# A change to a kernel

A Trainium2 kernel in raw Bass. Each change is traced through the code before it is run; then its result is given, and at the end why.

## The inputs

From the reference program:

~~~python
D_MODEL = 1024
BATCH = 1
SEQ = 128
DEPTH = 2
DEC_BATCH = 1
DEC_SEQ = 512
PAST_LEN = 128
GRID_W = 64
EPS = 1e-6
ROPE_THETA = 10000.0
QBLOCK = 128
NEG_INF = -1e30
NA_HEADS = 6
NA_DH = 64
NA_WIN_R = 8
NA_WIN_C = 16
NA_QB = NA_WIN_C
NA_KB = 2 * NA_WIN_C
NA_WIDTH = NA_HEADS * NA_DH
POOL_WINDOWS = (2, 4, 8, 16)
POOL_G = 64
POOL_WIDTH = POOL_G * len(POOL_WINDOWS)
MLA_HEADS = 6
MLA_NOPE = 64
MLA_ROPE = 32
MLA_QK = MLA_NOPE + MLA_ROPE
MLA_V = 64
MLA_Q_RANK = 256
MLA_KV_RANK = 128
MLA_WIDTH = MLA_HEADS * MLA_V
MIX_WIDTH = NA_WIDTH + POOL_WIDTH + MLA_WIDTH
IN_SPLITS = (NA_WIDTH, NA_WIDTH, NA_WIDTH, POOL_WIDTH, MLA_Q_RANK, MLA_KV_RANK, MLA_ROPE)
IN_WIDTH = sum(IN_SPLITS)
PEER_HEADS = 8
PEER_NKEYS = 128
PEER_NEXP = PEER_NKEYS * PEER_NKEYS
PEER_DKEY = 128
PEER_TOPK = 16
PEER_TOK_BLOCK = 128
kernel_name = 'hybrid_flow_backbone_step'
~~~

The reference program's inputs, by name, type and shape:

~~~text
x_prompt: float32 [1, 128, 1024]
x_sample: float32 [1, 512, 1024]
c: float32 [1, 1024]
cache_nat_k: float32 [1, 2, 128, 6, 64]
cache_nat_v: float32 [1, 2, 128, 6, 64]
cache_mla_ckv: float32 [1, 2, 128, 128]
cache_mla_krope: float32 [1, 2, 128, 32]
c_ctx: float32 [1024]
w_mod: float32 [2, 1024, 6144]
b_mod: float32 [2, 6144]
norm1: float32 [2, 1024]
norm2: float32 [2, 1024]
w_in: float32 [2, 1024, 1824]
na_q_norm: float32 [2, 64]
na_k_norm: float32 [2, 64]
na_rel_bias: float32 [2, 6, 15, 31]
pool_w: float32 [2, 4, 64, 64]
pool_scale: float32 [2, 256]
mla_cq_norm: float32 [2, 256]
mla_ckv_norm: float32 [2, 128]
mla_w_uq: float32 [2, 256, 6, 96]
mla_w_ukv: float32 [2, 128, 6, 128]
mla_q_norm: float32 [2, 96]
mla_k_norm: float32 [2, 96]
w_out: float32 [2, 1024, 1024]
peer_wq: float32 [2, 1024, 1024]
peer_subkeys: float32 [2, 2, 128, 64]
peer_u: float32 [2, 16384, 1024]
peer_v: float32 [2, 16384, 1024]
~~~

## The kernel

This version passes the check below. Parts that the changes do not touch are left out, as marked.

~~~python
import numpy as np
import concourse.bass as bass
from concourse import mybir
from contextlib import ExitStack
P = 128
D = 1024
KC = D // P
LAYERS = 2
NB = 5
CTX = NB
NKB = NB + 1
GRID_W, ROWS, STRIP = 64, 8, 16
EPS = 1e-6
HEADS = 6
DH = 64
# ... lines 16 to 21 left out
PH, NKEYS, TOPK = 8, 128, 16
# ... lines 23 to 30 left out
CHUNK.update(A=("in", 0, WIDTH), B=("in", WIDTH, WIDTH), C=("in", 2 * WIDTH, WIDTH),
             D=("in", 3 * WIDTH, POOL_W + QR), E=("in", 3 * WIDTH + POOL_W + QR, KVR + ROPE),
             P0=("pool", 0, 0), P1=("pool", 1, 0), o0=("out", 0, 512), o1=("out", 512, 512),
             q0=("q", 0, 512), q1=("q", 512, 512))
SLOTS = 2
GROUP = ((0,), (1, 2, 3, 4))
TAILS = ((0,), (1,), (2, 3, 4))
# ... lines 38 to 44 stand in the diff
def key_blocks(kind, b):
    if b == 0:
        return [0]
    if kind == "mla":
# ... lines 49 to 59 left out
class Steps:
    def __init__(self, sem, steps):
        self.sem, self.no = sem, {step: i + 1 for i, step in enumerate(steps)}
    def at(self, step):
# ... lines 64 to 66 left out
class Slots:
    def __init__(self, full, turns):
        self.full, self.n = full, len(full)
        self.turns, self.no = turns, {key: i for i, key in enumerate(turns)}
    def slot(self, key):
        return self.no[key] % self.n
    def before(self, key):
        i = self.no[key]
        return self.turns[i - self.n] if i >= self.n else None
    def fills(self, key):
        return self.full[self.slot(key)]
    def filled(self, key):
        return self.fills(key), self.no[key] // self.n + 1
class Banks:
    def __init__(self, full, free):
        self.full, self.free, self.n = full, free, len(full)
        self.at, self.turn, self.prior = {}, {}, {}
        self.latest, self.count = [None] * self.n, [0] * self.n
        self.empty_from = [-1] * self.n
    def place(self, key, n, now, until):
        spots = [(i,) for i in range(self.n)] if n == 1 else [(0, 1), (2, 3)]
        spots = [s for s in spots if all(self.empty_from[i] <= now for i in s)]
        assert spots, ("no bank is empty", key, now)
# ... lines 90 to 92 left out
        self.at[key], self.turn[key] = best, self.count[lead]
        self.prior[key] = [p for p in dict.fromkeys(self.latest[i] for i in best) if p is not None]
        for i in best:
            self.latest[i], self.empty_from[i] = key, until
    def lead(self, key):
        return self.at[key][0]
    def before(self, key):
        return self.prior[key]
# ... lines 101 to 104 left out
    def filled(self, key):
        return self.full[self.lead(key)], self.turn[key]
    def freed(self, key):
        return self.free[self.lead(key)], self.turn[key]
def chunk_of(step):
# ... lines 110 to 112 left out
    if kind == "pr":
# ... lines 114 to 121 left out
def cost(step):
    kind = step[0]
    if kind == "pr":
        return {"D": 7.0, "E": 2.4}.get(step[1], 5.3)
    if kind == "q":
        return 1.8 * len(TAILS[step[2]])
    if kind == "pd":
        return 7.0 if step[2] else 0.5
    return {"mrow": 7.0, "nT": 1.8, "tu": 0.7, "ct": 0.7, "cq": 0.4, "up": 2.0, "uT": 1.3, "ck": 0.3, "kp": 1.3,
            "kT": 1.3, "py": 0.4, "s": 1.0, "pt": 1.0, "pv": 0.6, "ot": 1.8, "o": 8.8}.get(kind, 0.2)
def modulation(l, first, last):
    out = []
    for m in range(first, last):
        out += [("mrow", l, m)]
        out += [("mcol", l, m)] * (m not in (4, 5, 10, 11))
    return out
def norm1(l, g):
    blocks, out = GROUP[g], []
    if g:
        out += [("lx", l, b) for b in blocks[:2]]
    for i in range(len(blocks) + 1):
        if i < len(blocks):
            out += [("nx", "n1", l, blocks[i])]
        if i:
            out += [("nT", "n1", l, blocks[i - 1])]
            out += [("lx", l, b) for b in blocks[i + 1:i + 2] if g]
    return out
def heads_of_prompt(l):
    b = 0
    return [("pr", "A", l, b), ("pr", "B", l, b), ("sc", "A", l, b), ("pr", "C", l, b), ("tu", "A", l, b),
            ("sc", "B", l, b), ("pr", "D", l, b), ("tu", "B", l, b), ("sc", "D", l, b), ("pr", "E", l, b),
            ("cq", l, b), ("sc", "E", l, b), ("up", l, b), ("ck", l, b), ("us", l, b), ("kp", l, b), ("uT", l, b),
            ("kv", l, b), ("pd", l, 0, 0), ("py", l, 0, b), ("ks", l, b), ("pd", l, 0, 1), ("py", l, 1, b),
            ("kT", l, b)]
def heads_of_sample(l):
    blocks, out = GROUP[1], []
    n = len(blocks)
    for ch in "AB":
        for i in range(n + 2):
            if 1 <= i <= n:
                out += [("sc", ch, l, blocks[i - 1])]
            if i < n:
                out += [("pr", ch, l, blocks[i])]
            if 1 <= i <= n:
# ... lines 166 to 194 stand in the diff
        out += [("py", l, g, b) for b in blocks]
    return out
# ... lines 197 to 206 stand in the diff
def items_of(kind, blocks):
    return [(kind, b, h) for b in blocks for h in range(HEADS)]
def tail(l, t):
    blocks, out = TAILS[t], []
    n = len(blocks)
    out += [("ot", l, blocks[0])]
    for i in range(n + 1):
        if i < n:
            out += [("o", l, blocks[i], 0), ("o", l, blocks[i], 1)]
        if i:
            out += [("nT", "n2", l, blocks[i - 1])]
        if i < n:
            out += [("nx", "n2", l, blocks[i])]
        if i + 1 < n:
            out += [("ot", l, blocks[i + 1])]
    out += [("q", l, t, h) for h in range(PH)]
    return out
def blend(main, other):
    out, j = [], 0
    for i, step in enumerate(main):
        out += [step]
        while j < len(other) and (j + 1) * len(main) <= (i + 1) * len(other):
            out += [other[j]]
            j += 1
    return out + other[j:]
def row_steps(first, end):
    out = []
    for r in range(first, end):
        out += [("row", r)]
        past = r - V_LAG - 2
        if past >= 0 and past % BLOCK_ROWS == BLOCK_ROWS - 1:
            out += [("fin", past // BLOCK_ROWS), ("st", past // BLOCK_ROWS)]
    return out
def weave(first, end, mixer):
    total = sum(cost(s) for s in mixer)
    out, i, done, n = [], 0, 0.0, end - first
    for step in row_steps(first, end):
        out += [step]
        if step[0] != "row" or step[1] % TOPK == TOPK - 1:
            continue
        share = total * (step[1] - first + 1) / n
        while i < len(mixer) and done + cost(mixer[i]) / 2 <= share:
            done += cost(mixer[i])
            out += [mixer[i]]
            i += 1
    return out + mixer[i:]
def prompt_mixer(l):
# ... lines 254 to 277 stand in the diff
    if kind == "vec":
        return [(("vec", step[1]), 1, step), (("subk", step[1]), 1, step)]
    if kind == "mrow":
        return [(("r", step[1], step[2]), 1, step)]
# ... lines 282 to 285 left out
    if kind == "pr":
# ... lines 287 to 291 left out
    if kind == "cq":
        return [(("cqt", *step[1:]), 1, step)]
    if kind == "ck":
        return [(("ckt", *step[1:]), 1, step)]
    if kind == "up":
        return [(("uq", *step[1:]), 2, ("us", *step[1:]))]
    if kind == "kp":
        return [(("ukv", *step[1:]), 2, ("kv", *step[1:]))]
    if kind in ("uT", "kT"):
        return [(("qmt" if kind == "uT" else "kmt", *step[1:], part), 1, step) for part in range(2)]
# ... lines 302 to 307 left out
    if kind == "pt":
# ... lines 309 to 318 left out
    if kind == "fin":
        l, b = divmod(step[1], NB)
        return [(("g", 1, l, b, j), 1, step) for j in range(2)]
    if kind == "row" and step[1] % TOPK == TOPK - 1 and step[1] // TOPK + 3 < UNITS:
        return [(("score", step[1] // TOPK + 3), 1, ("row", step[1] + 1))]
    if kind == "top":
        return [(("score", step[1]), 1, step)]
    if kind == "score":
        return [(step, 1, ("row", 0))]
    return []
def build(nc, x_prompt, x_sample, c, c_ctx, cache_nat_k, cache_nat_v, cache_mla_ckv, cache_mla_krope,
          w_mod, b_mod, norm1, norm2, w_in, na_q_norm, na_k_norm, rel_bias, pool_w, pool_scale, mla_cq_norm,
# ... lines 331 to 334 left out
    with ExitStack() as ctx:
        def sb(name, free, dt=f32, parts=P):
            return ctx.enter_context(nc.sbuf_tensor(name, [parts, free], dt))
        sems = {}
        def sem(name):
            if name not in sems:
                sems[name] = ctx.enter_context(nc.semaphore(name))
            return sems[name]
        def family(name, n):
            return [sem(f"{name}{i}") for i in range(n)]
        XP = sb("x_prompt_block", D)
        HO = sb("h_or_mixed", NB * D)
# ... lines 347 to 355 stand in the diff
        block_sum = sb("block_sum", D)
        gate_rows = sb("gate_rows", 2 * D, parts=2)
        rows = [sb(f"vec_rows{l}", P) for l in range(LAYERS)]
        skT = [sb(f"subkeys_t{l}", 2 * NKEYS) for l in range(LAYERS)]
# ... lines 360 to 381 left out
        idx_st = sb("experts", 4 * TOPK, u32)
        gate_st = sb("gates", 4 * TOPK)
        dots = sb("dots", 2 * TOPK)
        gel = sb("gelu_dots", 2 * TOPK)
# ... lines 386 to 397 stand in the diff
        mixed = hT
        def chunk_view(no, n=512):
            s = no % SLOTS
            return WR[:, s * KC * 512:(s + 1) * KC * 512].rearrange("p (k n) -> p k n", k=KC)[:, :, 0:n]
# ... lines 402 to 404 left out
        qm_S = ML[0:QK, 0:3072].rearrange("p (h t) -> p h t", h=HEADS)
        km_S = ML[0:QK, 3072:6912].rearrange("p (h t) -> p h t", h=HEADS)
        v_mla_S = ML[:, 6912:8832].rearrange("p (b h e) -> p b h e", b=5, h=HEADS)
# ... lines 408 to 417 left out
            return tile[:, :, i * P:(i + 1) * P]
        u_ring = [RI[:, i * D:(i + 1) * D] for i in range(U_RING)]
        v_ring = [RI[:, (U_RING + i) * D:(U_RING + i + 1) * D] for i in range(V_RING)]
        xn1 = [SC[:, D * i:D * (i + 1)] for i in range(2)]
# ... lines 422 to 430 stand in the diff
        mod_row = SC[0:2, 2560:3072]
        o_T = SC[:, 0:D].rearrange("p (k t) -> p k t", k=KC)
        gated = SC[:, 2048:2560]
        tk, t_o = {}, 512
# ... lines 435 to 439 left out
        assert t_o == 1283
# ... lines 441 to 448 left out
        def of_unit(unit):
            return slice(unit % 4 * TOPK, (unit % 4 + 1) * TOPK)
        plan = whole_order()
        when = {step: i for i, step in enumerate(plan)}
        assert len(when) == len(plan)
        def of_kind(*kinds):
            return [s for s in plan if s[0] in kinds]
        banks = Banks(family("bank_full", 4), family("bank_free", 4))
        for i, step in enumerate(plan):
            for key, n, until in fills_of(step):
                banks.place(key, n, i, when[until])
# ... lines 460 to 466 left out
        stat_turns, qn_turns, sq_turns = [], [], []
        for step in plan:
            kind = step[0]
            if kind == "nx" or kind == "pr" and step[1] != "C":
                stat_turns += [step[1:]]
            elif kind in ("up", "kv"):
                stat_turns += [("uq" if kind == "up" else "ukv", *step[1:])]
            if kind == "pr" and step[1] != "C" or kind in ("up", "kv"):
                sq_turns += [stat_turns[-1]]
            if kind == "sc":
                qn_turns += [step[1:]]
# ... lines 478 to 484 stand in the diff
        lat_turns = [("uq" if s[0] == "cq" else "ukv", *s[1:]) for s in of_kind("cq", "ck")]
        ot_turns = [s[1:] for s in of_kind("ot")]
        n2_turns = [s[1:] for s in of_kind("nx") if s[1] == "n2"]
        def prior(turns, key, n=1):
# ... lines 489 to 495 stand in the diff
                    "uq": ("qmt", l, b, 1), "ukv": ("kmt", l, b, 1)}[k]
        def stat_cols(tile, key, n):
            s = 8 * stats.slot(key)
            return tile[:, s:s + n]
        def item_name(i):
            return items[i][1:]
        def last_part(item):
            return ("pt", *item, len(turn_parts(*item[1:3])) - 1)
        def turned_by_dve(item, part):
            return item[1] == "mla" and item[2] > 0 and part == 0
        chunks, chunk_end = [], {}
        for step in plan:
# ... lines 508 to 511 left out
                chunk_end[ch] = step
        chunk_no = {ch: i for i, ch in enumerate(chunks)}
        next_chunk = {chunk_end[ch]: i + SLOTS for i, ch in enumerate(chunks) if i + SLOTS < len(chunks)}
        ends = [when[chunk_end[ch]] for ch in chunks]
# ... lines 516 to 522 stand in the diff
        k_out, v_out, latent_out, y_out = (sem(n) for n in ("k_out", "v_out", "latent_out", "y_out"))
        x_stored = family("x_stored", 4)
        setup = sem("setup")
        ROWS_CLEARED, IDENT_CLEARED, IDENTITY, SKT_CLEARED, IOTA_I, SET_UP = 2, 3, 5, 7, 8, 9
        silu_done, vec_cols = sem("silu_done"), sem("vec_cols")
        mod_ready = Steps(sem("mod_cols_ready"), [s for s in of_kind("mcol") if s[2] in (3, 9)])
        squares = Steps(sem("squares_ready"), [k for k in sq_turns if k[0] in ("A", "B", "uq", "ukv")])
# ... lines 530 to 532 left out
        keys_scaled = Steps(sem("keys_scaled"), of_kind("ks"))
        gained = Steps(sem("gain_applied"), [k for s in plan for k in (
            [s[1:]] if s[0] == "sc" and s[1] != "D" else [("uq", *s[1:])] if s[0] == "us" else
            [("ukv", *s[1:])] if s[0] == "ks" else [])])
        roped = Steps(sem("roped"), [("uq" if s[0] == "us" else "ukv", *s[1:]) for s in of_kind("us", "ks")
                                     if 1 <= s[2] < NB])
        rope_step = sem("rope_step")
        pool_in_ready = Steps(sem("pool_in_ready"), [s[2:] for s in of_kind("pr") if s[1] == "D"])
        rope_keys = Steps(sem("rope_keys_copied"), [s[2:] for s in of_kind("pr") if s[1] == "E"])
        values_ready = Steps(sem("mla_values_ready"), [s[1:] for s in of_kind("kp")])
        assembled = Steps(sem("keys_assembled"), [s[1:] for s in of_kind("kv")])
        biased_items = [s[1:] for s in items if s[2] == "na" and s[3] > 0]
        bias_added = Steps(sem("bias_added"), biased_items)
        mask_added = Steps(sem("mask_added"), biased_items)
        maxima = Steps(sem("maxima_ready"), [s[1:] for s in items])
# ... lines 548 to 550 left out
        sum_gated = sem("peer_sum_gated")
        u_in, v_in = family("u_row_in", U_RING), family("v_row_in", V_RING)
        u_done, v_done, tokens_ready = sem("u_rows_done"), sem("v_rows_done"), sem("tokens_ready")
        idx_ready, gelu_ready, weights_ready = sem("experts_ready"), sem("gelu_ready"), sem("expert_weights_ready")
# ... lines 555 to 560 stand in the diff
            if step[0] == "mrow":
                return banks.filled(("r", *step[1:]))
            if step[0] == "pr":
                return banks.filled(step[1:])
            return banks.filled(step)
        def rows_scaled(key):
# ... lines 567 to 569 left out
            if k == "ukv":
                return keys_scaled.done(("ks", l, b))
# ... lines 572 to 578 left out
        def _(sp):
# ... lines 580 to 594 left out
            def load_vectors(l):
                if l == 0:
                    sp.wait_ge(setup, ROWS_CLEARED)
                for a, n, src in ((V_BMOD, 48, b_mod[l]), (V_N1, KC, norm1[l]), (V_N2, KC, norm2[l]),
# ... lines 599 to 604 left out
            def load_prompt():
                sp.dma_start(XP[:, :], x_prompt).then_inc(xp_in, 16)
            def load_gains(l):
                if l:
                    sp.wait_ge(mask_added.sem, mask_added.at([k for k in biased_items if k[0] == l - 1][-1]))
                    sp.wait_ge(*banks.filled(("pv", l - 1, "na", NB - 1)))
# ... lines 611 to 621 left out
            def load_cached(l):
                if l:
                    sp.wait_ge(*banks.filled(("pv", l - 1, "na", NB - 1)))
# ... lines 625 to 628 left out
            def load_to_norm(l, b):
# ... lines 630 to 633 left out
                    sp.wait_ge(*banks.filled(("o", l, 0, 1)))
                    sp.wait_ge(*banks.filled(("n2", l, 0, 1)))
                if l:
                    sp.wait_ge(x_stored[b - 1], 16)
# ... lines 638 to 643 stand in the diff
                sp.wait_ge(*banks.filled(("ukv", l, CTX)))
                sp.wait_ge(*roped.done(("ukv", l, NB - 1)))
                for h in range(HEADS):
                    for r in range(ROWS):
# ... lines 648 to 651 left out
            def store_keys(ch, l, b):
                if ch == "B" and b == 0:
                    sp.wait_ge(*gained.done(("B", l, 0)))
                    sp.dma_start(new_k[l], qn(("B", l, 0))[:, 0:WIDTH]).then_inc(k_out, 16)
                if ch == "E" and b == 0:
                    sp.wait_ge(*gained.done(("E", l, 0)))
                    sp.dma_start(new_ckv[l], qn(("E", l, 0))[:, 0:KVR]).then_inc(latent_out, 16)
                    sp.wait_ge(*rope_keys.done((l, 0)))
                    sp.dma_start(new_krope[l], krope[:, 0:ROPE]).then_inc(latent_out, 16)
# ... lines 661 to 664 left out
            def store_block(n):
                l, b = divmod(n, NB)
# ... lines 667 to 669 left out
                if l == 0:
                    sp.dma_start(x_mid[(b - 1) * P:b * P, :], xb(b)).then_inc(x_stored[b - 1], 16)
                else:
                    dst = y_prompt if b == 0 else y_sample[(b - 1) * P:b * P, :]
                    sp.dma_start(dst, xb(b)).then_inc(y_out, 16)
            does = {"w0": first_weights, "lv": load_vectors, "lxp": load_prompt, "lg": load_gains,
                    "k0": load_constants, "lc": load_cached, "lx": load_to_norm, "lX": load_x, "lb": load_bias,
                    "sc": store_keys, "pr": store_values, "st": store_block}
            for step in plan:
# ... lines 679 to 682 left out
            sp.wait_ge(y_out, 16 * NB)
            sp.wait_ge(k_out, 16 * LAYERS)
            sp.wait_ge(v_out, 16 * LAYERS)
            sp.wait_ge(latent_out, 32 * LAYERS)
            for i in range(4):
                sp.wait_ge(x_stored[i], 16)
        @block.gpsimd
        def _(pool):
# ... lines 691 to 703 left out
            def rstd(key, n, mul, add):
                pool.wait_ge(*stats.filled(key))
                if stats.before(key):
                    pool.wait_ge(*rows_scaled(stats.before(key)))
                g.tensor_scalar(stat_cols(stp, key, n), stat_cols(stat, key, n), mul, add,
                                ALU.mult, ALU.add).then_inc(stat_biased, 1)
                pool.wait_ge(stat_biased, rstd_ready.at(key))
# ... lines 711 to 714 left out
            def project(ch, l, b):
                if ch != "C":
                    n, mul, add = {"A": (HEADS, 1.0, DH * EPS), "B": (HEADS, 1.0 / DH, EPS),
                                   "D": (1, 1.0 / QR, EPS), "E": (1, 1.0 / KVR, EPS)}[ch]
                    rstd((ch, l, b), n, mul, add)
            def queries_up(l, b):
                rstd(("uq", l, b), HEADS, 1.0, QK * EPS)
            def keys_up(l, b):
                rstd(("ukv", l, b), HEADS, 1.0 / QK, EPS)
            def rope(key):
                if not 1 <= key[2] < NB:
                    return
                b, done = key[2], roped.at(key)
# ... lines 728 to 730 left out
                for s in range(2):
                    src = v.rearrange("p h (a s i) -> p h a s i", a=2, s=2)[:, :, :, 1 - s, :]
                    dst = turned.rearrange("p h (a s i) -> p h a s i", a=2, s=2)[:, :, :, s, :]
# ... lines 734 to 742 left out
                g.tensor_tensor(v, v, turned, ALU.add).then_inc(roped.sem, 1)
                pool.wait_ge(*roped.done(key))
            def rope_queries(l, b):
                rope(("uq", l, b))
            def rope_keys_of(l, b):
                rope(("ukv", l, b))
            def gather(table, ring, row_in, row_done, row):
                n = len(ring)
                if row >= n:
                    pool.wait_ge(row_done, row - n + 1)
                col = row // TOPK % 4 * TOPK + row % TOPK
                g.indirect_dma_start(ring[row % n], None, table,
                                     bass.IndirectOffsetOnAxis(ap=idx_st[:, col:col + 1], axis=0),
                                     ).then_inc(row_in[row % n], 16)
            def row_u(row):
                if row % TOPK == 0:
                    pool.wait_ge(idx_ready, row // TOPK + 1)
                gather(peer_u, u_ring, u_in, u_done, row)
            def expert_row(r):
                if r == 0:
                    for row in range(U_RING):
                        row_u(row)
                v = r - V_LAG + V_RING
                if 0 <= v < ALL_ROWS:
                    gather(peer_v, v_ring, v_in, v_done, v)
                if r + U_RING < ALL_ROWS:
                    row_u(r + U_RING)
            does = {"nx": norm, "pr": project, "up": queries_up, "kv": keys_up, "us": rope_queries,
                    "ks": rope_keys_of, "row": expert_row}
            for step in plan:
# ... lines 773 to 775 left out
        def _(sc):
# ... lines 777 to 781 left out
            def stat_free(key):
                if stats.before(key):
                    sc.wait_ge(*rstd_ready.done(stats.before(key)))
            def norm(k, l, b):
                key = (k, l, b)
# ... lines 787 to 798 stand in the diff
                else:
                    sc.wait_ge(xn_in[(b - 1) % 2], 16 * (2 * l + (b - 1) // 2 + 1))
                    src, junk = xn1[(b - 1) % 2], HO[:, b * D:(b + 1) * D]
                a_.activation(junk, src, ACT.Square, accum_out=stat_cols(stat, key, 1)).then_inc(stats.fills(key), 1)
            def mod_row_evac(l, m):
                key = ("r", l, m)
                sc.wait_ge(*banks.filled(key))
                if m in (4, 5, 10, 11):
                    at = (m % 2) * 512 + (D if m > 5 else 0)
                    dst = gate_rows[:, at:at + 512]
# ... lines 809 to 842 left out
            def turn(ch, l, b):
                key = (ch + "t", l, b)
                dst = block_cols(b, qn_P, qn_S) if ch == "A" else block_cols(b, kn_P, kn_S)
# ... lines 846 to 858 left out
            def latent_queries(l, b):
                key = ("cqt", l, b)
                latent_free(("uq", l, b))
                sc.wait_ge(*banks.filled(key))
                for j in range(2):
                    ins = a_.activation(lat_T[:, j, :], bank(key)[:, j * P:(j + 1) * P], ACT.Copy,
                                        scale=cols[:, V_CQ + j:V_CQ + j + 1])
                ins.then_inc(banks.frees(key), 1)
            def queries_up(l, b):
                key = ("uq", l, b)
# ... lines 869 to 872 left out
            def heads_evac(name, l, b, tile):
                for part, (h0, h1) in enumerate(((0, 4), (4, 6))):
                    key = (name, l, b, part)
                    sc.wait_ge(*banks.filled(key))
                    a_.activation(tile[:, h0:h1, :],
                                  bank(key)[0:QK, 0:(h1 - h0) * P].rearrange("p (h t) -> p h t", h=h1 - h0),
# ... lines 879 to 885 stand in the diff
                heads_evac("kmt", l, b, block_cols(b, km_P, km_S))
            def latent_keys(l, b):
                key = ("ckt", l, b)
                latent_free(("ukv", l, b))
                sc.wait_ge(*banks.filled(key))
                a_.activation(lat_T[:, 0, :], bank(key)[:, 0:P], ACT.Copy).then_inc(banks.frees(key), 1)
            def values(l, b):
                key = ("ukv", l, b)
# ... lines 894 to 899 left out
            def key_squares(l, b):
                key = ("ukv", l, b)
# ... lines 902 to 904 left out
            def pooled(l, grp, g):
                key = ("pd", l, grp, g)
                if g:
                    sc.wait_ge(*banks.filled(("py", l, 0, GROUP[grp][-1])))
                elif grp:
                    sc.wait_ge(*banks.filled(("kmt", l, CTX, 1)))
                    sc.wait_ge(*roped.done(("ukv", l, NB - 1)))
                else:
                    sc.wait_ge(*stats.filled(("ukv", l, 0)))
# ... lines 914 to 919 left out
            def exponentials(l, kind, b, h):
# ... lines 921 to 925 left out
                if h == 0 and rss.before(rkey):
                    sc.wait_ge(*inv_ready.done(rss.before(rkey)))
                sc.wait_ge(*maxima.done(item))
                at = HEADS * rss.slot(rkey) + h
                src = bank(key) if n <= 512 else wide(key)
                a_.activation(prob[i % 2][:, 0:n], src[:, 0:n], ACT.Exp, bias=nmax[:, i % 2:i % 2 + 1],
                              accum_out=rsum[:, at:at + 1]).then_inc(banks.frees(key), 1)
            def turn_probs(l, kind, b, h):
                item = (l, kind, b, h)
                i = item_no[item]
                for part, (lo, hi) in enumerate(turn_parts(kind, b)):
                    if not turned_by_dve(item, part):
                        key = ("pt", *item, part)
# ... lines 939 to 950 left out
                    a_.activation(o_T[:, 4 * part:4 * part + 4, :], bank(key).rearrange("p (k t) -> p k t", k=4),
                                  ACT.Copy).then_inc(banks.frees(key), 1)
            def queries_evac(l, t, h):
# ... lines 954 to 964 stand in the diff
                sc.wait_ge(top_ready, unit + 1)
                a_.activation(tk["ex"], tk["tv"], ACT.Exp, bias=tk["nmx"],
                              accum_out=tk["sum"]).then_inc(gexp_ready, 1)
            def gelu(unit):
                e = unit % 2
                sc.wait_ge(u_done, (unit + 1) * TOPK)
                a_.activation(gel[:, e * TOPK:(e + 1) * TOPK], dots[:, e * TOPK:(e + 1) * TOPK],
                              ACT.Gelu_apprx_tanh).then_inc(gelu_ready, 1)
            def diagonal(row):
                unit, k = divmod(row, TOPK)
                if k == 0:
                    sc.wait_ge(weights_ready, unit + 1)
                if row >= DIAGS:
                    sc.wait_ge(v_done, row - DIAGS + 1)
                col, at = unit % 2 * TOPK + k, row % DIAGS
                a_.activation(diags[:, at * P:(at + 1) * P], ident[:, :], ACT.Copy,
                              scale=wgt[:, col:col + 1]).then_inc(diag_ready, 1)
            def expert_row(r):
                unit, k = divmod(r, TOPK)
                if k == 0 and 1 <= unit <= UNITS:
                    gelu(unit - 1)
                if 0 <= r - DIAG_LAG < ALL_ROWS:
# ... lines 987 to 989 left out
                past = r - V_LAG
# ... lines 991 to 996 left out
            does = {"vec": vectors, "nx": norm, "nT": norm_evac, "mrow": mod_row_evac, "pr": project, "tu": turn,
                    "ct": cached_turn, "cq": latent_queries, "up": queries_up, "uT": queries_turn,
                    "ck": latent_keys, "kp": values, "kv": key_squares, "kT": keys_turn, "pd": pooled,
                    "s": exponentials, "pt": turn_probs, "ot": mixed_turn, "q": queries_evac, "top": gate_exp,
                    "row": expert_row}
            for step in plan:
# ... lines 1003 to 1005 left out
        def _(dve):
            v_ = nc.vector
            def heads(ap, n=HEADS):
                return ap.rearrange("p (h e) -> p h e", h=n)
            def vectors(l):
                if l == 0:
                    dve.wait_ge(setup, SET_UP)
                key = ("vec", l)
# ... lines 1014 to 1022 left out
            def mod_cols(l, m):
# ... lines 1024 to 1028 left out
                dve.wait_ge(*banks.freed(("vec", l)))
# ... lines 1030 to 1041 left out
            def norm(k, l, b):
                key = (k, l, b)
                dve.wait_ge(*rstd_ready.done(key))
                if k == "n2":
                    dst, src = xn2, xb(b)
                elif b == 0:
                    dst, src = xn1[0], xb(0)
# ... lines 1049 to 1060 left out
                ins.then_inc(banks.frees(key), 1)
            def head_sums(key, view):
                dve.wait_ge(*squares.done(key))
                if stats.before(key):
# ... lines 1065 to 1071 stand in the diff
                        dve.wait_ge(k_out, 16 * (old[1] + 1))
                    if old[0] == "E" and old[2] == 0:
                        dve.wait_ge(latent_out, 32 * (old[1] + 1))
            def per_head(key, dst, src, h0, n):
# ... lines 1076 to 1083 left out
            def project(ch, l, b):
                key = (ch, l, b)
                if ch in "AB":
                    head_sums(key, heads(sq[:, 0:WIDTH]))
                elif ch == "D":
                    dve.wait_ge(*stats.filled(key))
                    v_.tensor_copy(pool_in[:, max(b - 1, 0), :], bank(key)[:, 0:POOL_W]).then_inc(pool_in_ready.sem, 1)
                elif ch == "E":
                    dve.wait_ge(*stats.filled(key))
                    if b == 0 and l:
                        dve.wait_ge(latent_out, 32 * l)
                    v_.tensor_copy(krope[:, b * ROPE:(b + 1) * ROPE],
                                   bank(key)[:, KVR:KVR + ROPE]).then_inc(rope_keys.sem, 1)
            def scale(ch, l, b):
# ... lines 1098 to 1100 left out
                if ch in "AB":
                    rows_ = heads(qn(key)[:, 0:WIDTH])
                    per_head(key, rows_, heads(bank(key)[:, 0:WIDTH]), 0, HEADS).then_inc(banks.frees(key), 1)
                    dve.wait_ge(*banks.freed(key))
                    gain_mul(key, rows_, G_NQ if ch == "A" else G_NK, DH)
# ... lines 1106 to 1109 left out
                if ch == "E":
                    dve.wait_ge(*banks.freed(key))
                    gain_mul(key, qn(key)[:, 0:KVR], G_CKV, KVR)
            def queries_up(l, b):
                head_sums(("uq", l, b), heads(sq))
            def scale_queries(l, b):
                key = ("uq", l, b)
                q = heads(qn(key))
# ... lines 1118 to 1125 left out
            def assemble(l, b):
                key = ("ukv", l, b)
                qn_free(key)
                km = heads(qn(key))
# ... lines 1130 to 1134 left out
                if b < NB:
# ... lines 1136 to 1140 left out
                head_sums(key, heads(sq))
            def scale_keys(l, b):
                key = ("ukv", l, b)
                km = heads(qn(key))
# ... lines 1145 to 1147 left out
                dve.wait_ge(*keys_scaled.done(("ks", l, b)))
                gain_mul(key, km, G_MK, QK)
            def pooled(l, g, b):
# ... lines 1151 to 1153 left out
                v_.tensor_tensor(HO[:, b * D + a0:b * D + a0 + 2 * POOL_G], bank(key)[:, 0:2 * POOL_G],
                                 gains[:, G_POOL + 2 * POOL_G * g:G_POOL + 2 * POOL_G * (g + 1)],
                                 ALU.mult).then_inc(banks.frees(key), 1)
            def score_maxima(l, kind, b, h):
# ... lines 1158 to 1162 left out
                if kind == "na" and b > 0:
# ... lines 1164 to 1182 left out
            def turn_probs(l, kind, b, h):
                item = (l, kind, b, h)
                i = item_no[item]
                for part, (lo, hi) in enumerate(turn_parts(kind, b)):
                    if turned_by_dve(item, part):
                        key = ("pt", *item, part)
# ... lines 1189 to 1194 left out
            def head_values(l, kind, b, h):
# ... lines 1196 to 1198 left out
                at = HEADS * rss.slot(rkey)
                dve.wait_ge(*banks.filled(key))
                v_.reciprocal(rinv[:, :], rsum[:, at:at + HEADS]).then_inc(inv_ready.sem, 1)
                dve.wait_ge(*inv_ready.done(rkey))
                a0 = b * D + (0 if kind == "na" else WIDTH + POOL_W)
                v_.tensor_tensor(heads(HO[:, a0:a0 + WIDTH]), heads(bank(key)[:, 0:WIDTH]),
                                 rinv[:, :].unsqueeze(2).broadcast_to([P, HEADS, DH]),
# ... lines 1206 to 1213 stand in the diff
                dve.wait_ge(*banks.filled(step))
                v_.tensor_copy(gated, bank(gkey)).then_inc(banks.frees(gkey), 1)
                dve.wait_ge(*banks.freed(gkey))
                v_.tensor_tensor(gated, bank(step), gated, ALU.mult).then_inc(banks.frees(step), 1)
                xs = xb(b)[:, j * 512:(j + 1) * 512]
# ... lines 1219 to 1222 left out
            def topk(unit):
                layer, done = unit // (NB * PH), [0]
# ... lines 1225 to 1230 left out
                key = ("score", unit)
# ... lines 1232 to 1302 left out
                if unit >= 4:
                    dve.wait_ge(v_done, (unit - 3) * TOPK)
# ... lines 1305 to 1310 left out
                assert done[0] == TOP_STEPS, done
# ... lines 1312 to 1314 left out
            def weights(unit):
                mine = slice(unit % 2 * TOPK, (unit % 2 + 1) * TOPK)
# ... lines 1317 to 1320 left out
            def finish(n):
                l, b = divmod(n, NB)
# ... lines 1323 to 1329 left out
                v_.tensor_tensor(xb(b), xb(b), block_sum[:, :], ALU.add).then_inc(x_updated.sem, 1)
            ahead = [iter(())]
            def expert_row(r):
                unit, k = divmod(r, TOPK)
# ... lines 1334 to 1337 left out
                if r < ALL_ROWS:
                    if r % BLOCK_ROWS == 0:
                        dve.wait_ge(tokens_ready, r // BLOCK_ROWS + 1)
                    dve.wait_ge(u_in[r % U_RING], 16 * (r // U_RING + 1))
                    col = unit % 2 * TOPK + k
                    v_.tensor_tensor_reduce(out=u_ring[r % U_RING], in0=u_ring[r % U_RING], in1=tokens[:, :], scale=1.0,
# ... lines 1344 to 1348 left out
            does = {"vec": vectors, "mcol": mod_cols, "nx": norm, "nT": norm_evac, "pr": project, "sc": scale,
                    "up": queries_up, "us": scale_queries, "kv": assemble, "ks": scale_keys, "py": pooled,
                    "s": score_maxima, "pt": turn_probs, "pv": head_values, "o": mixer_out, "top": whole_topk,
                    "fin": finish, "row": expert_row}
            for step in plan:
# ... lines 1354 to 1356 left out
        def _(pe):
            t_ = nc.tensor
            def empty(key):
                for old in banks.before(key):
                    pe.wait_ge(*banks.freed(old))
# ... lines 1362 to 1368 left out
            def vectors(l):
# ... lines 1370 to 1372 left out
                transposes(("vec", l), [rows[l][:, :]])
# ... lines 1374 to 1400 left out
            def project(name, l, b):
# ... lines 1402 to 1405 left out
                if name == "A":
# ... lines 1407 to 1411 left out
            def turn(ch, l, b):
# ... lines 1413 to 1422 left out
            def queries_up(l, b):
                key = ("uq", l, b)
# ... lines 1425 to 1428 left out
                for a in range(2):
                    for kk in range(2):
                        ins = t_.matmul(dst[:, a, 0:288], lat_T[:, kk, :], w_uq[:, kk, 288 * a:288 * (a + 1)],
# ... lines 1432 to 1464 left out
            def pool_sums(l, grp, g):
                key = ("pd", l, grp, g)
                empty(key)
                pe.wait_ge(*pool_in_ready.done((l, GROUP[grp][-1])))
# ... lines 1469 to 1495 left out
            def scores(l, kind, b, h):
# ... lines 1497 to 1513 left out
                if kind == "mla":
                    tile, keys = block_cols(b, qm_P, qm_S), km_S if grp else km_P
                    lhs, keys = tile[:, h, :], keys[:, h, :]
                else:
                    lo = DH * (h % 2)
                    tile, keys = block_cols(b, qn_P, qn_S), kn_S if grp else kn_P
                    lhs, keys = tile[lo:lo + DH, h // 2, :], keys[lo:lo + DH, h // 2, :]
# ... lines 1521 to 1524 left out
                else:
                    blocks = key_blocks(kind, b)
# ... lines 1527 to 1537 left out
            def head_values(l, kind, b, h):
                item, key, grp = (l, kind, b, h), ("pv", l, kind, b), group_of(b)
                dst = empty(key) if h == 0 else bank(key)
                for part in range(len(turn_parts(kind, b))):
                    pe.wait_ge(*banks.freed(("pt", *item, part)))
# ... lines 1543 to 1550 left out
                blocks = key_blocks(kind, b)
# ... lines 1552 to 1567 left out
            def gate(which, l, b, j):
# ... lines 1569 to 1571 left out
                at = which * D + j * 512
                t_.matmul(dst, ident[0:2, cnd:cnd + 1].broadcast_to([2, P]), gate_rows[:, at:at + 512],
                          start=True, stop=False)
                for g in range(4):
                    row = V_BMOD + (5 if which else 2) * KC + 4 * j + g
# ... lines 1577 to 1590 left out
            def queries(l, t, h):
                key, ch, blocks = ("q", l, t, h), (l, f"q{h // 4}", t), TAILS[t]
# ... lines 1593 to 1614 left out
            def expert_row(r):
                unit, k = divmod(r, TOPK)
                if r < ALL_ROWS and r % BLOCK_ROWS == 0:
# ... lines 1618 to 1620 left out
                    ins.then_inc(tokens_ready, 1)
                row = r - V_LAG
                if 0 <= row < ALL_ROWS:
# ... lines 1624 to 1626 left out
                    pe.wait_ge(diag_ready, row + 1)
                    pe.wait_ge(v_in[row % V_RING], 16 * (row // V_RING + 1))
                    at = row % DIAGS
# ... lines 1630 to 1644 left out
def _tables():
# ... lines 1646 to 1654 left out
    at = (np.arange(ROWS)[None, :, None] * GRID_W + np.arange(4)[:, None, None] * STRIP
# ... lines 1656 to 1668 left out
        key = (s - 1) * STRIP + np.arange(SPAN)
# ... lines 1670 to 1715 left out
~~~

## The check

Each version is built for the chip and then run in the instruction-level simulator with its race detector on. The run must end, and the outputs must be finite and agree with the reference within bounds. A version can fail by a data race, a semaphore race, a deadlock, NaN or inf, wrong values, a read of memory that it has not written, or a refusal by the build. The simulator fills memory that was never written with NaN and refuses most reads of bytes that still belong to an earlier tile.

## Change 1, to the kernel above

~~~diff
--- before.py
+++ after.py
@@ -38,7 +38,7 @@
 UNITS = LAYERS * NB * PH
 BLOCK_ROWS = PH * TOPK
 ALL_ROWS = UNITS * TOPK
-U_RING, V_RING, DIAGS = 4, 4, 8
+U_RING, V_RING, DIAGS = 4, 4, 7
 V_LAG, DIAG_LAG = 20, 18
 def near(n):
     return list(range(max(0, n - 1), min(3, n + 1) + 1))
@@ -166,29 +166,31 @@
                 out += [("tu", ch, l, blocks[i - 1])]
     out += [("ct", l)]
     out += [("pr", "C", l, b) for b in blocks]
-    for i in range(n + 1):
-        if i:
+    for i in range(n + 2):
+        if i < n:
+            out += [("pr", "D", l, blocks[i])]
+        if 1 <= i <= n:
             out += [("us", l, blocks[i - 1])]
         if i < n:
-            out += [("pr", "D", l, blocks[i])]
-        if i:
-            out += [("uT", l, blocks[i - 1])]
+            out += [("sc", "D", l, blocks[i]), ("cq", l, blocks[i])]
+        if i >= 2:
+            out += [("uT", l, blocks[i - 2])]
         if i < n:
-            out += [("sc", "D", l, blocks[i]), ("cq", l, blocks[i]), ("up", l, blocks[i])]
+            out += [("up", l, blocks[i])]
     keys = blocks + (CTX,)
-    for i in range(n + 2):
-        if i:
-            out += [("ks", l, keys[i - 1])]
+    for i in range(n + 3):
         if i < n:
             out += [("pr", "E", l, keys[i])]
-        if i:
-            out += [("kT", l, keys[i - 1])]
+        if 1 <= i <= n + 1:
+            out += [("ks", l, keys[i - 1])]
         if i < n:
             out += [("sc", "E", l, keys[i])]
         if i <= n:
-            out += [("ck", l, keys[i]), ("kp", l, keys[i]), ("kv", l, keys[i])]
-        if i == n + 1:
-            break
+            out += [("ck", l, keys[i]), ("kp", l, keys[i])]
+        if i >= 2:
+            out += [("kT", l, keys[i - 2])]
+        if i <= n:
+            out += [("kv", l, keys[i])]
     out += [("lb", l)]
     for g in range(2):
         out += [("pd", l, 1, g)]
@@ -197,10 +199,10 @@
 def attention(l, items):
     out = []
     for i in range(len(items) + 2):
+        if 1 <= i <= len(items):
+            out += [("pt", l, *items[i - 1])]
         if i < len(items):
             out += [("s", l, *items[i])]
-        if 1 <= i <= len(items):
-            out += [("pt", l, *items[i - 1])]
         if i >= 2:
             out += [("pv", l, *items[i - 2])]
     return out
@@ -254,24 +256,27 @@
     att = attention(l, items_of("mla", GROUP[0]) + items_of("na", GROUP[0]))
     return heads_of_prompt(l), att
 def sample_front(l):
-    return (norm1(l, 1) + heads_of_sample(l) + attention(l, items_of("mla", GROUP[1]))
-            + [("lX", l, b) for b in GROUP[1]] + attention(l, items_of("na", TAILS[1])) + tail(l, 1))
+    return (norm1(l, 1) + heads_of_sample(l) + [("lX", l, 1)]
+            + attention(l, items_of("mla", TAILS[1]) + items_of("na", TAILS[1])) + tail(l, 1))
 def sample_back(l):
-    return attention(l, items_of("na", TAILS[2])) + tail(l, 2)
+    return (attention(l, items_of("mla", TAILS[2])) + [("lX", l, b) for b in TAILS[2]]
+            + attention(l, items_of("na", TAILS[2])) + tail(l, 2))
 def whole_order():
     heads, att = prompt_mixer(0)
-    plan = [("lv", 0), ("w0",), ("lxp",), ("vec", 0), ("lg", 0), ("k0",), ("lc", 0)]
-    plan += modulation(0, 0, 4) + norm1(0, 0) + heads + blend(att, modulation(0, 4, 10)) + tail(0, 0)
+    plan = [("lv", 0), ("lxp",), ("w0",), ("vec", 0), ("lg", 0), ("k0",), ("lc", 0)]
+    square, turn = norm1(0, 0)
+    plan += [square] + modulation(0, 0, 4) + [turn] + heads + blend(att, modulation(0, 4, 10)) + tail(0, 0)
     plan += [("top", 0), ("top", 1), ("score", 2)]
-    plan += weave(0, 84, modulation(0, 10, 12) + sample_front(0))
-    plan += weave(84, 128 + 64, sample_back(0))
+    plan += weave(0, 94, modulation(0, 10, 12) + sample_front(0))
+    plan += weave(94, 218, sample_back(0))
     heads, att = prompt_mixer(1)
     plan += [("lv", 1), ("vec", 1), ("lg", 1), ("lc", 1)]
-    plan += weave(192, 512 + 64, modulation(1, 0, 10) + norm1(1, 0) + heads + att + tail(1, 0))
+    plan += weave(218, 288, modulation(1, 0, 10))
+    plan += weave(288, 512 + 64, norm1(1, 0) + heads + att + tail(1, 0))
     plan += row_steps(576, 640 + 24)
-    plan += weave(664, 640 + 88, modulation(1, 10, 12) + sample_front(1))
-    plan += weave(728, 768 + 64, sample_back(1))
-    plan += row_steps(832, ALL_ROWS + V_LAG + 2)
+    plan += weave(664, 640 + 94, modulation(1, 10, 12) + sample_front(1))
+    plan += weave(734, 768 + 90, sample_back(1))
+    plan += row_steps(858, ALL_ROWS + V_LAG + 2)
     return plan
 def fills_of(step):
     kind = step[0]
@@ -347,9 +352,9 @@
         NA = sb("na_qkv", 5376)
         ML = sb("mla_qkv_or_x_and_queries", 8832)
         RI = sb("expert_rows", (U_RING + V_RING) * D)
-        PQ = sb("prompt_queries", PH * P)
+        PQ = sb("first_queries", PH * P)
         WR = sb("weight_ring", SLOTS * KC * 512)
-        SC = sb("scratch", 3200)
+        SC = sb("scratch", 3776)
         GB = sb("bias_or_small_weights", 2304)
         TK = sb("topk", 1283)
         diags = sb("weight_diagonals", DIAGS * P)
@@ -386,12 +391,14 @@
         wgt = sb("expert_weights", 2 * TOPK)
         x_mid = nc.dram_tensor("x_between_layers", (4 * P, D), f32).ap()
         def xb(b):
-            return XP[:, :] if b == 0 else ML[:, (b - 1) * D:b * D]
+            if b < 2:
+                return HO[:, 0:D] if b else XP[:, :]
+            return ML[:, (b - 2) * D:(b - 1) * D]
         def x_home(l, b):
             rows_ = slice((b - 1) * P, b * P)
             return x_prompt if b == 0 else (x_mid if l else x_sample)[rows_, :]
         def pq_of(b):
-            at = PQ[:, :] if b == 0 else ML[:, (3 + b) * D:(4 + b) * D]
+            at = PQ[:, :] if b < 2 else ML[:, (1 + b) * D:(2 + b) * D]
             return at.rearrange("p (h t) -> p h t", h=PH)
         def hT(b, k):
             return HO[:, b * D + k * P:b * D + (k + 1) * P]
@@ -422,9 +429,9 @@
         xn2 = SC[:, D:2 * D]
         pool_in = SC[:, 0:4 * POOL_W].rearrange("p (b n) -> p b n", b=4)
         sq = SC[:, 1024:1600]
-        qnb = [SC[:, 1600 + 576 * i:1600 + 576 * (i + 1)] for i in range(2)]
-        turned = SC[:, 2752:2944].rearrange("p (h e) -> p h e", h=HEADS)
-        lat_T = SC[:, 2944:3200].rearrange("p (k t) -> p k t", k=2)
+        qnb = [SC[:, 1600 + 576 * i:1600 + 576 * (i + 1)] for i in range(3)]
+        turned = SC[:, 3328:3520].rearrange("p (h e) -> p h e", h=HEADS)
+        lat_T = SC[:, 3520:3776].rearrange("p (k t) -> p k t", k=2)
         d_T = [SC[0:POOL_G, 1024:1024 + 2 * n].rearrange("p (g t) -> p g t", g=2) for n in (P, 4 * P)]
         prob = [SC[:, 640 * i:640 * (i + 1)] for i in range(2)]
         prob_T = [SC[:, 1280 + 640 * i:1280 + 640 * (i + 1)].rearrange("p (k q) -> p k q", k=5) for i in range(2)]
@@ -478,7 +485,12 @@
             elif kind in ("us", "kv"):
                 qn_turns += [("uq" if kind == "us" else "ukv", *step[1:])]
         stats = Slots(family("sums_ready", 4), stat_turns)
-        qns = Slots([None] * 2, qn_turns)
+        qn_at, qn_prior, in_slot, side = {}, {}, [None] * 3, 0
+        for key in qn_turns:
+            if key[0] in ("uq", "ukv"):
+                side = 1 - side
+            i = {"A": 0, "B": 1, "D": 0, "E": 0}.get(key[0], 1 + side)
+            qn_at[key], qn_prior[key], in_slot[i] = i, in_slot[i], key
         items = of_kind("s")
         item_no = {s[1:]: i for i, s in enumerate(items)}
         rss = Slots([None] * 2, [s[1:4] for s in items if s[4] == 0])
@@ -489,7 +501,7 @@
             i = turns.index(key)
             return turns[i - n] if i >= n else None
         def qn(key):
-            return qnb[qns.slot(key)]
+            return qnb[qn_at[key]]
         def flipped(key):
             k, l, b = key
             return {"A": ("At", l, b), "B": ("Bt", l, b), "D": ("cqt", l, b), "E": ("ckt", l, b),
@@ -516,7 +528,7 @@
         assert all(ends[i] < ends[i + 1] for i in range(len(ends) - 1))
         xp_in, xs_in, vectors_in, subkeys_in, gains_in, const_in = (
             sem(n) for n in ("x_prompt_in", "x_sample_in", "vectors_in", "subkeys_in", "gains_in", "const_in"))
-        xn_in = family("x_to_norm_in", 2)
+        xn_in, x1_in = family("x_to_norm_in", 2), sem("x_sample_first_in")
         cached_in, cached_v_in, small_in, bias_in = (
             sem(n) for n in ("cached_in", "cached_v_in", "small_in", "bias_in"))
         weights_in = family("weights_in", SLOTS)
@@ -555,6 +567,9 @@
         gates_ready, diag_ready, sum_copied = sem("gates_staged"), sem("diagonals_ready"), sem("peer_sum_copied")
         top_ready, gexp_ready = sem("top_ready"), sem("gate_exp_ready")
         topk_step, steps_allowed = sem("topk_step"), sem("steps_allowed")
+        def position(key):
+            unit = key[1]
+            return when[("row", (unit - 3) * TOPK + TOPK - 1)] if unit > 2 else -1
         def chunk_in(ch):
             return weights_in[chunk_no[ch] % SLOTS], 16 * (chunk_no[ch] // SLOTS + 1)
         def multiplied(step):
@@ -638,6 +653,10 @@
                 sp.dma_start(xn1[i], x_home(l, b)).then_inc(xn_in[i], 16)
             def load_x(l, b):
                 if b == 1:
+                    sp.wait_ge(tokens_ready, NB * l + 1)
+                    sp.dma_start(xb(1), x_home(l, 1)).then_inc(x1_in, 16)
+                    return
+                if b == 2:
                     sp.wait_ge(*banks.filled(("pv", l, "mla", NB - 1)))
                 sp.dma_start(xb(b), x_home(l, b)).then_inc(xs_in, 16)
             def load_bias(l):
@@ -787,12 +806,15 @@
                 stat_free(key)
                 if k == "n2":
                     sc.wait_ge(*x_updated.done(("o", l, b, 1)))
+                    if b == 0:
+                        sc.wait_ge(latent_out, 32 * (l + 1))
                     if prior(n2_turns, key):
                         sc.wait_ge(*banks.filled((*prior(n2_turns, key), 1)))
                     src, junk = xb(b), xn2
                 elif b == 0:
                     if l:
                         sc.wait_ge(*x_updated.done(("fin", 0)))
+                        sc.wait_ge(x_stored[0], 16)
                     else:
                         sc.wait_ge(xp_in, 16)
                     src, junk = xb(0), HO[:, 0:D]
@@ -879,7 +901,7 @@
                                   ACT.Copy).then_inc(banks.frees(key), 1)
             def queries_turn(l, b):
                 if l and b == 1:
-                    for i in range(4):
+                    for i in range(1, 4):
                         sc.wait_ge(x_stored[i], 16)
                 heads_evac("qmt", l, b, block_cols(b, qm_P, qm_S))
             def keys_turn(l, b):
@@ -954,11 +976,15 @@
                 key, n = ("q", l, t, h), len(TAILS[t])
                 sc.wait_ge(*banks.filled(key))
                 if n == 1:
+                    if t or l:
+                        before = (NB * l + t - 1 if t else 1) * PH + h
+                        assert position(("score", before)) < when[key]
+                        sc.wait_ge(*banks.filled(("score", before)))
                     dst = pq_of(TAILS[t][0])[:, h, :]
                     a_.activation(dst, bank(key)[:, 0:P], ACT.Copy).then_inc(banks.frees(key), 1)
                 else:
                     b0 = TAILS[t][0]
-                    dst = ML[:, (3 + b0) * D:(3 + b0 + n) * D].rearrange("p (b h t) -> p b h t", b=n, h=PH)[:, :, h, :]
+                    dst = ML[:, (1 + b0) * D:(1 + b0 + n) * D].rearrange("p (b h t) -> p b h t", b=n, h=PH)[:, :, h, :]
                     a_.activation(dst, bank(key)[:, 0:n * P].rearrange("p (b t) -> p b t", b=n),
                                   ACT.Copy).then_inc(banks.frees(key), 1)
             def gate_exp(unit):
@@ -1065,7 +1091,7 @@
                     dve.wait_ge(*rstd_ready.done(stats.before(key)))
                 v_.tensor_reduce(stat_cols(stat, key, HEADS), view, AX.X, ALU.add).then_inc(stats.fills(key), 1)
             def qn_free(key):
-                old = qns.before(key)
+                old = qn_prior[key]
                 if old:
                     dve.wait_ge(*banks.filled(flipped(old)))
                     if old[0] == "B" and old[2] == 0:
@@ -1206,8 +1232,10 @@
                                  ALU.mult).then_inc(banks.frees(key), 1)
             def mixer_out(l, b, j):
                 step, gkey = ("o", l, b, j), ("g", 0, l, b, j)
-                if b and j == 0:
-                    dve.wait_ge(xs_in, 64 * (l + 1))
+                if b == 1 and j == 0:
+                    dve.wait_ge(x1_in, 16 * (l + 1))
+                elif b and j == 0:
+                    dve.wait_ge(xs_in, 48 * (l + 1))
                 if prior(of_o, step):
                     dve.wait_ge(*x_updated.done(prior(of_o, step)))
                 dve.wait_ge(*banks.filled(gkey))
~~~

### Trace

1. The diff in order:
   - DIAGS goes from 8 to 7.
   - In `heads_of_sample`, D/uq and E/ukv gain one more pipeline stage.
   - In `attention`, `pt` of item i-1 now precedes `s` of item i.
   - `sample_front` and `sample_back` split the mla items by tail.
   - Plan: `nx` of the prompt precedes modulation; weave bounds become 94, 218, 288, 734 and 858.
   - SC grows to 3776; block 1's x goes to `HO[:, 0:D]`; block 1's queries share PQ; blocks 2..4 shift down in ML.
   - `qnb` has three slots chosen by `qn_at`; `turned` and `lat_T` move up.
   - New waits: `x1_in`, `tokens_ready`, `latent_out`, `x_stored`, and `("score", before)`; `xs_in` is waited at 48.

2. DIAGS. ACT makes diagonal r-18 at row step r, and PE reads diagonal r-20. The wait is `v_done, row - DIAGS + 1`, so at step r it needs r-24, which PE issues at step r-4. Slot row % 7 is reused only after its reader, with no cycle. The tile is `DIAGS * P` and the index is `row % DIAGS`, which agree.

3. Space. SC adds 2304 bytes per partition and diags drops 512, a net 1792. Many tiles are left out, so no total can be formed. SC views: slots 1600:2176, 2176:2752, 2752:3328; turned 3328:3520; lat_T 3520:3776. The last ends exactly at 3776.

4. `qn_at`. Layer 0 prompt: A0, B1, D0, E0, uq side 1 gives slot 2, ukv side 0 gives slot 1. Sample: uq 2,1,2,1 and ukv 2,1,2,1,2. Layer 1 prompt therefore has uq in slot 1 and ukv in slot 2. Can B's store to `new_k` be overwritten? In layer 0 ukv, in layer 1 uq, is next in slot 1, and `qn_free` waits `k_out, 16 * (old[1] + 1)`. That closes B in both layers.

5. E's store reads SC 1600:1728 and is no longer followed at once by a key that waits `latent_out`. Does the prompt's attention overwrite it? `key_blocks` gives [0], so prob_T uses 1280:1408 and 1920:2048 only. d_T of the prompt is 1024:1280, o_T is 0:1024, gated is 2048:2560. The first overlap is xn2 (1024:2048), written first by ACT, where `if b == 0: sc.wait_ge(latent_out, 32 * (l + 1))` now stands. DVE's xn2 follows through rstd. The SP load into xn1[1] waits for the n2 bank of block 0, which is later still. Two stores of 16 make 32 per layer, the full count.

6. mod_row (2560:3072) now overlaps slots 1 and 2. In layer 0 the blended `mrow` follows uT and kT on PE; ACT writes after the row's bank is filled, and the Trainium skill's page on TensorE says matmuls complete in program order, so the transposes have finished reading. DVE writes slot 2 again only after `mcol` of m = 9, whose bank PE fills after reading mod_row. Ordered.

7. Pipeline for uq, n = 4. us(j) sits in trip j+1. Its slot was held by uq(j-2), and `flipped` needs uT(j-2), which sits in trip j. Trip 0 has pr D, sc D, cq, up; trip 2 has pr D(2), us(1), sc D(2), cq(2), uT(0), up(2); trip 5 has uT(3) only. All four are covered. For keys, kv(j) needs kT(j-2), placed just before it in trip j; trip 6 places kT of CTX, the fifth key. The first kv follows uT(3) from the earlier loop. D and E in slot 0 need cq(i-1) or ck(i-1), both placed earlier. No cycle.

8. Banks in that loop: the uq pair, pr D and one held score make four, and us frees the pair before cq or uT asks. kp holds ukv while kT takes one bank at a time; both kmt parts end at the same step. The choice of bank is in left-out lines, so wide `s` beside pv and a held score cannot be fully counted.

9. Stats have four slots: in this loop the turns are D(i), uq(i), so Pool's wait for `stats.before` is for D(i-2) or uq(i-2). us(i-2) came one trip before. For E the same holds with ks(i-2). sq written by pr D(i) follows head_sums of uq(i-1) in the plan. `latent_free` follows up or kp of the previous turn.

10. Attention order. PE turns item i-1 before scoring item i; ACT's exp(i-1) needs maxima(i-1), both already earlier. DVE's pt(i-1) waits for nothing of item i. prob_T[i%2] is written at pt(i) in trip i+1, after pv(i-2) in trip i. No cycle arises.

11. x of block 1 in `HO[:, 0:D]`. The last readers of the prompt's hT(0) are the q matmuls and the token transposes at rows 0 and 640. `sp.wait_ge(tokens_ready, NB * l + 1)` gives 1 and 6, increments from PE at those rows, before the lX steps (weaves from 0 and 664). Sample norms write HO from D upward. Block 1 finishes at r = 277; the next write of HO 0:D is ACT's square in the weave from 288, behind `x_stored[0], 16`. `mixer_out` waits x1_in 16 or 32 for block 1, and 48 or 96 for three loads on xs_in. Counts are full.

12. q(0,1,h) waits for score h; unit 7's score is filled at row 79, and the q steps come after it because they are the last steps of the mixer and the share at row 78 is only 79/94. Unit 8 needs the new queries at row 95, after all of weave 0..94. Layer 1: score 47 at row 719, unit 48 at row 735, weave ends at 734. Prompt of layer 1 waits for units 8..15, last at row 207, before 288. The back tails end at 218 and 858; their first scores are at rows 223 and 863. All assertions hold.

13. ML: x of 2..4 takes 0:3072, exactly qm_S, loaded after pv mla of block 4 is filled. Queries take 3072:6144, over km_S, dead by then. In layer 1, `for i in range(1, 4)` covers the three x homes still in ML before qmt writes them; unit 39's score is at row 591, before 664. Prompt views lie in left-out lines, but the occupied part of ML only shrinks.

14. Early `nx`: lxp precedes w0, ACT waits `xp_in`, and DVE writes xn1[0] in 0:1024, clear of mod_row. The transpose comes after mcol, so nothing circular appears. Gate rows for m 4 and 5 of layer 1 start at 218, after the last `o` of layer 0; m 10 and 11 stay past row 661.

15. No failure follows from the printed lines. The riskiest new access is ACT's xn2 write over E's store, closed by the `latent_out` wait; next is block 1's x over hT(0), closed by `tokens_ready`. What remains open is bank placement and SBUF space in unseen lines. The forecast is a pass.

Verdict before the run: it passes the check (chance of passing: 82 in 100).

### Result

The version passed the check.

## Why change 1 passed

A near version failed with a data race:

~~~text
RaceCondition: Single-core race (core 0)
WRITE(scratch) without proper synchronization with prior op READ(scratch) that updates latent_out to 48, but this WRITE only waited on latent_out >= 32. The prior op is SDMA packets on HWDGE queue of SP (qSPDynamicHW) engines 0,1,2,3,4,5,6,7,8,9,10,11,12,13,14,15 (#161 on engine 0).
Prior Instruction I-287 :  SP DMACopy wait:S[gain_applied]>=29 out=[dt.float32@out_new_ckv_set+16384:[[128, 128], [1, 128]]] in=[dt.float32@scratch_set+1600:[[3776, 128], [1, 128]]] queue=qSPDynamicHW mode=Copy oob_is_err=True cce_op=AluOpType.bypass single_packet=False ant_dge_precooked=True  update:S[latent_out]+=16
[cut]
~~~

From that version to this one:

~~~diff
--- before.py
+++ after.py
@@ -807,4 +807,6 @@
                 if k == "n2":
                     sc.wait_ge(*x_updated.done(("o", l, b, 1)))
+                    if b == 0:
+                        sc.wait_ge(latent_out, 32 * (l + 1))
                     if prior(n2_turns, key):
                         sc.wait_ge(*banks.filled((*prior(n2_turns, key), 1)))
~~~

The riskiest access is the `xn2` write in the prompt's tail. E's `new_ckv` store reads `qn(("E", l, 0))[:, 0:KVR]`. That is scratch 1600:1728 now that `qn_at` puts E in slot 0, and `xn2 = SC[:, D:2 * D]` covers it.

Under the old `Slots([None] * 2, qn_turns)`, `ukv` came two turns after E in the same slot. Its `qn_free` therefore waited `latent_out, 32 * (old[1] + 1)` before attention and the tail. In the new map the prompt's `uq` and `ukv` use slots 1 and 2, and slot 0 is next taken by the sample's A, after the tail. The new ACT wait `latent_out, 32 * (l + 1)` under `if b == 0` restores the order. DVE's own `xn2` write follows ACT's through `rstd_ready`.

The near version lacks only those two lines. Its message names the read of scratch+1600 with `gain_applied>=29`, layer 1's prompt E by count (26 in layer 0, then A, B, E), and a write that waited only for 32. The writer is not named; it is likely the `n2` write. The 32 matches DVE's `latent_out, 32 * l` before `krope`. The rule, from the message, is that a compute engine's write over bytes a DMA reads must be ordered after that DMA's completion; a wait for that DMA's count does this. The Trainium skill's DMA page says only the full increment shows that a DMA has finished.

The trace in hindsight. The forecast was right. Step 5 decided it: it found `xn2` as the first overlap with E's store and named the wait that the near version lacks. Step 2 is false in "it needs r-24, which PE issues at step r-4": `v_done` counts rows, so a count of r-24 means row r-25, issued at step r-5. Slot reuse is still ordered. The other numbers recount correctly. Steps 3 and 8 left SBUF space and bank placement open, since those lines are left out; the build and the simulator run settle both. Steps 9, 10 and 13 rested partly on unprinted lines for `latent_free`, DVE's `pt` waits and the prompt views. The run found no fault there either. Nothing was run on a chip.

To carry over. When a scratch buffer rotation is remapped, check for each slot that a DMA store reads whether the old next user carried the wait for that store, and whether another view of the same bytes is now written first without it.
